# A change to a kernel

A Trainium2 kernel in Tile. Each change is traced through the code before it is run; then its result is given, and at the end why.

## The inputs

From the reference program:

~~~python
D_MODEL = 1024
BATCH = 1
SEQ = 512
DEPTH = 2
N_EVEN = (DEPTH + 1) // 2
N_ODD = DEPTH // 2
ROPE_THETA = 10000.0
NORM_EPS = 1e-6
Q_BLOCK = 128
HG_W = D_MODEL // 2
HGRN_HEAD_DIM = 128
HGRN_HEADS = HG_W // HGRN_HEAD_DIM
HGRN_CHUNK = 64
MLA_NOPE_DIM = 128
MLA_ROPE_DIM = 64
MLA_V_DIM = 128
MLA_HEADS = (D_MODEL - HG_W) // MLA_V_DIM
MLA_Q_LORA = 3 * D_MODEL // 8
MLA_KV_LORA = D_MODEL // 4
MLA_QK_DIM = MLA_NOPE_DIM + MLA_ROPE_DIM
MLA_SCALE = MLA_QK_DIM ** -0.5
AB_SIZES = (HG_W,) * 5 + (MLA_Q_LORA, MLA_KV_LORA, MLA_ROPE_DIM)
AB_IN = sum(AB_SIZES)
AB_SPLITS = tuple(int(s) for s in np.cumsum(AB_SIZES)[:-1])
AB_MIX = HG_W + MLA_HEADS * MLA_V_DIM
DIFF_HEAD_DIM = 64
DIFF_HEADS = D_MODEL // (2 * DIFF_HEAD_DIM)
DIFF_SCALE = DIFF_HEAD_DIM ** -0.5
C_IN = 3 * D_MODEL
FFN_HIDDEN = ((8 * D_MODEL + 3 * 256 - 1) // (3 * 256)) * 256
kernel_name = 'hgrn2_mla_diffattn_hybrid_encoder'
F32 = jnp.float32
_drawn_inputs = setup_inputs
def setup_inputs(seed: int = 0) -> dict:
    key = jax.random.key(seed)
    ks = jax.random.split(key, 22)
    def w(i, shape, fan_in):
        return jax.random.normal(ks[i], shape, F32) * (fan_in ** -0.5)
    def gain(i, shape):
        return 1.0 + 0.02 * jax.random.normal(ks[i], shape, F32)
    return {
        'x': jax.random.normal(ks[0], (BATCH, SEQ, D_MODEL), F32),
        'norm_attn': gain(1, (DEPTH, D_MODEL)),
        'norm_ffn': gain(2, (DEPTH, D_MODEL)),
        'ffn_w_gate': w(3, (DEPTH, D_MODEL, FFN_HIDDEN), D_MODEL),
        'ffn_w_up': w(4, (DEPTH, D_MODEL, FFN_HIDDEN), D_MODEL),
        'ffn_w_down': w(5, (DEPTH, FFN_HIDDEN, D_MODEL), FFN_HIDDEN),
        'ab_w_in': w(6, (N_EVEN, D_MODEL, AB_IN), D_MODEL),
        'hgrn_lower_bound': 0.5 * jax.random.normal(ks[7], (2, N_EVEN + 1, HG_W), F32),
        'hgrn_out_norm': gain(8, (N_EVEN, HG_W)),
        'mla_q_norm': gain(9, (N_EVEN, MLA_Q_LORA)),
        'mla_w_uq': w(10, (N_EVEN, MLA_Q_LORA, MLA_HEADS * MLA_QK_DIM), MLA_Q_LORA),
        'mla_kv_norm': gain(11, (N_EVEN, MLA_KV_LORA)),
        'mla_w_ukv': w(12, (N_EVEN, MLA_KV_LORA, MLA_HEADS * (MLA_NOPE_DIM + MLA_V_DIM)), MLA_KV_LORA),
        'ab_w_out': w(13, (N_EVEN, AB_MIX, D_MODEL), AB_MIX),
        'c_w_in': w(14, (N_ODD, D_MODEL, C_IN), D_MODEL),
        'diff_lambda_q1': 0.1 * jax.random.normal(ks[15], (N_ODD, DIFF_HEAD_DIM), F32),
        'diff_lambda_k1': 0.1 * jax.random.normal(ks[16], (N_ODD, DIFF_HEAD_DIM), F32),
        'diff_lambda_q2': 0.1 * jax.random.normal(ks[17], (N_ODD, DIFF_HEAD_DIM), F32),
        'diff_lambda_k2': 0.1 * jax.random.normal(ks[18], (N_ODD, DIFF_HEAD_DIM), F32),
        'diff_out_norm': gain(19, (N_ODD, 2 * DIFF_HEAD_DIM)),
        'c_w_out': w(20, (N_ODD, D_MODEL, D_MODEL), D_MODEL),
        'final_norm': gain(21, (D_MODEL,)),
    }
def setup_inputs(seed=0):
    import zlib
    import numpy as np
    out = dict(_drawn_inputs(seed))
    spreads = {}
    factors = {'hgrn_out_norm': 34.011,
     'mla_q_norm': 8.0,
     'mla_kv_norm': 8.0,
     'diff_lambda_k2': 3.996,
     'diff_out_norm': 31.93,
     'final_norm': 7.573,
     'norm_ffn': 8.0}
    for name, (base, spread) in spreads.items():
        noise = np.random.default_rng([zlib.crc32(name.encode()), seed]).standard_normal(out[name].shape)
        drawn = base * np.exp(spread * noise) if base else spread * noise
        out[name] = __import__('jax').numpy.asarray(drawn.astype(out[name].dtype))
    for name, factor in factors.items():
        out[name] = (out[name] * factor).astype(out[name].dtype)
    return out
~~~

## The kernel

This version passes the check below. Parts that the changes do not touch are left out, as marked.

~~~python
import math
from contextlib import ExitStack
import numpy as np
import concourse.bass as bass
import concourse.tile as tile
from concourse import mybir
F32 = mybir.dt.float32
F32R = mybir.dt.float32r
U8 = mybir.dt.uint8
AF = mybir.ActivationFunctionType
ALU = mybir.AluOpType
AX = mybir.AxisListType
T = 512
D = 1024
FFN = 2816
NB = 4
EPS = 1e-6
HD = 128
MLA_SCALE = 192 ** -0.5
DIFF_SCALE = 64 ** -0.5
LAMBDA_INIT = 0.8 - 0.6 * math.exp(-0.3)
GROUPS = [(0, 8), (8, 8), (16, 6)]
VA, VF, VO, VQ, VKV, VD, VL = 0, 16, 32, 36, 39, 41, 42
NV = 58
def ap(t, off, dims):
    a = t[:]
    return bass.AP(a.tensor, a.offset + off, [list(a.ap[0])] + [list(d) for d in dims])
# ... lines 28 to 39 left out
    for hp in range(4):
# ... lines 41 to 47 left out
def ffn_plan(l):
    plan = []
    for g0, gn in GROUPS:
# ... lines 51 to 59 left out
    return plan
def drain(gen):
    while True:
        try:
            next(gen)
        except StopIteration as e:
            return e.value
def weave(*threads):
    state = [[0.0, 1.0 / n, g] for g, n in threads]
    while state:
        t = min(state, key=lambda s: s[0])
        try:
            next(t[2])
            t[0] += t[1]
        except StopIteration:
            state.remove(t)
TWO = [(0, 128), (128, 128)]
class Kernel:
    def __init__(self, ctx, tc, ins, out):
        self.tc, self.nc, self.ins, self.out = tc, tc.nc, ins, out
        self.const = ctx.enter_context(tc.tile_pool(name="const", bufs=1))
        self.pool = ctx.enter_context(tc.tile_pool(name="work", bufs=1))
        self.wp = ctx.enter_context(tc.tile_pool(name="weights", bufs=1))
        self.psum = ctx.enter_context(tc.tile_pool(name="psum", bufs=1, space=bass.MemoryType.PSUM))
# ... lines 84 to 95 left out
    def name(self, s):
        self.n += 1
        return f"{s}{self.n}"
    def s2(self, name, dt=F32):
        return self.pool.tile([128, 512], dt, tag="s2", name=self.name(name), bufs=18)
    def s4(self, name, dt=F32):
        return self.pool.tile([128, 2, 512], dt, tag="s4", name=self.name(name), bufs=19)
    def s8(self, name, dt=F32):
        return self.pool.tile([128, 4, 512], dt, tag="s8", name=self.name(name), bufs=6)
    def small(self, name, n, dt=F32):
        return self.pool.tile([128, n], dt, tag=f"small{n}", name=self.name(name), bufs=8)
    def mm(self, name="mm"):
        return self.psum.tile([128, 512], F32, tag="mm", name=self.name(name), bufs=2)
    def at(self, name="at"):
        return self.psum.tile([128, 512], F32, tag="at", name=self.name(name), bufs=6)
    def operand(self, n=8):
        store = {}
        def get(k):
            if k // 2 not in store:
                store[k // 2] = (self.s4("oph", F32R), self.s4("opl", F32R))
            return tuple(t[:, k % 2, :] for t in store[k // 2])
        return get
    def _load(self):
# ... lines 119 to 122 left out
        raw = self.wp.tile([128, 1024], F32, tag="raw", name=self.name("raw"), bufs=2)
# ... lines 124 to 139 left out
    def _split(self):
# ... lines 141 to 145 left out
        _, _, kn, _, cn = self.plan[i]
        n = kn * cn
        raw = self.raws.pop(i)
        hi = self.wp.tile([128, 1024], F32R, tag="whi", name=self.name("whi"), bufs=4)
        lo = self.wp.tile([128, 1024], F32R, tag="wlo", name=self.name("wlo"), bufs=4)
# ... lines 151 to 155 left out
    def weight(self, *key, ahead=2):
        i = self.n_used
        assert self.plan[i] == key, (self.plan[i], key)
        self.n_used += 1
        while self.n_split <= min(i + ahead, len(self.plan) - 1):
            self._split()
        _, _, kn, _, cn = key
        hi, lo = self.splits.pop(i)
        return tuple(t[:, :kn * cn].rearrange("p (k n) -> p k n", k=kn) for t in (hi, lo))
    def mm3(self, ps, lhs, rhs, first, last):
        mm = self.nc.tensor.matmul
        mm(ps, lhsT=lhs[0], rhs=rhs[0], start=first, stop=False)
        mm(ps, lhsT=lhs[0], rhs=rhs[1], start=False, stop=False)
        mm(ps, lhsT=lhs[1], rhs=rhs[0], start=False, stop=last)
    def hi_lo(self, src, hi, lo, scale=None):
        nc = self.nc
        if scale is None:
            nc.scalar.copy(hi, src)
            nc.vector.tensor_sub(lo, src, hi.bitcast(F32))
        else:
            nc.scalar.activation(hi, src, AF.Copy, scale=scale)
            nc.vector.scalar_tensor_tensor(lo, src, scale, hi.bitcast(F32), ALU.mult, ALU.subtract)
    def features(self, w, cols, ks, xop, bank=None):
        outs = [(bank or self.mm)() for _ in TWO]
        k_all = [k for k0, kn in ks for k in range(k0, k0 + kn)]
        for k0, kn in ks:
            wt = self.weight(w, k0, kn, cols, 256)
            for ps, (off, n) in zip(outs, TWO):
                for k in range(k0, k0 + kn):
                    self.mm3(ps[:], tuple(v[:, k - k0, off:off + n] for v in wt), xop(k),
                             k == k_all[0], k == k_all[-1])
                    if (k - k0) % 2 == 1 and not (k == k_all[-1] and ps is outs[-1]):
                        yield
        return outs
    def values(self, w, cols, xop, r):
        V = self.s4("v")
        wt = [self.weight(w, k, 4, cols, 256, ahead=a) for k, a in ((0, 2), (4, 1))]
        for b2 in range(2):
            ps = self.mm()
            for i in range(2):
                b = 2 * b2 + i
                for k in range(8):
                    self.mm3(ps[:, 256 * i:256 * i + 256], tuple(v[:, b * 128:(b + 1) * 128] for v in xop(k)),
                             tuple(v[:, k % 4, :] for v in wt[k // 4]), k == 0, k == 7)
                    if k % 4 == 3 and (i, k) != (1, 7):
                        yield
            for i in range(2):
                b = 2 * b2 + i
                self.nc.scalar.activation(V[:, b2, 256 * i:256 * i + 256], ps[:, 256 * i:256 * i + 256], AF.Copy,
                                          scale=r[:, b:b + 1])
            yield
        return V
    def token_rsqrt(self, ss, n):
        nc = self.nc
        m = self.small("ms", 4)
        nc.vector.tensor_scalar(m[:], ss, 1.0 / n, EPS, ALU.mult, ALU.add)
        r = self.small("rt", 4)
        nc.gpsimd.tensor_tensor(out=r[:], in0=m[:], in1=self.mhalf[:], op=ALU.pow)
        return r
    def spread(self, r):
        nc = self.nc
        ps = self.at("bc")
        for b in range(NB):
            nc.tensor.matmul(ps[:, b * 128:(b + 1) * 128], lhsT=r[:, b:b + 1].broadcast_to([128, 128]),
                             rhs=self.ident, start=True, stop=True)
        R = self.s2("R")
        nc.scalar.copy(R[:], ps[:])
        return R
    def sum_squares(self, sqs):
        nc = self.nc
        ps = self.at("ss")
        for b in range(NB):
            for i, s in enumerate(sqs):
                nc.tensor.matmul(ps[:, b:b + 1], lhsT=s[:, b * 128:(b + 1) * 128], rhs=self.ones[:, 0:1],
                                 start=i == 0, stop=i == len(sqs) - 1)
        return ps[:, 0:NB]
    def rms(self, sqs, n):
        r = self.token_rsqrt(self.sum_squares(sqs), n)
        return r, self.spread(r)
    def square(self, src):
        s = self.s2("sq")
        self.nc.scalar.activation(s[:], src, AF.Square)
        return s
    def back(self, o, scale):
        nc = self.nc
        n = self.s2("on")
        nc.vector.tensor_mul(n[:].rearrange("p (b v) -> p b v", b=NB), o[:].rearrange("p (b v) -> p b v", b=NB),
                             scale[:].unsqueeze(2).broadcast_to([128, NB, 128]))
        ps = self.at("ot")
        for b in range(NB):
            sl = slice(b * 128, (b + 1) * 128)
            nc.tensor.transpose(out=ps[:, sl], in_=n[:, sl], identity=self.ident)
        return ps
    def head_rsqrt(self, o):
        ss = self.small("hss", 4)
        for b in range(NB):
            sl = slice(b * 128, (b + 1) * 128)
            self.nc.scalar.activation(self.junk[:], o[:, sl], AF.Square, accum_out=ss[:, b:b + 1])
        return self.token_rsqrt(ss[:], HD)
    def load_x(self):
        xs = [self.s8("xs"), self.s8("xs")]
        for b in range(NB):
            self.nc.sync.dma_start(ap(xs[b // 2], 1024 * (b % 2), [[1, 1024]]),
                                   self.ins["x"][0, b * 128:(b + 1) * 128, :])
        return xs
    def x_block(self, xs, k):
        ps = self.at("xt")
        for b in range(NB):
            self.nc.tensor.transpose(out=ps[:, b * 128:(b + 1) * 128],
                                     in_=ap(xs[b // 2], 1024 * (b % 2) + 128 * k, [[1, 128]]), identity=self.ident)
        return ps
    def setup(self):
        nc, ins = self.nc, self.ins
        c = self.const
        cst = c.tile([128, 1152], F32, name="cst")
        self.mask = c.tile([128, 7, 128], U8, name="mask")
        self.vec = c.tile([128, NV], F32, name="vec")
        self.junk = c.tile([128, 128], F32, name="junk")
        self.ones = c.tile([128, 4], F32, name="ones")
        self.mhalf = c.tile([128, 4], F32, name="mhalf")
        self.ident, self.cos, self.sin = cst[:, 0:128], cst[:, 128:640], cst[:, 640:1152]
        nc.vector.memset(self.ones[:], 1.0)
        nc.vector.memset(self.mhalf[:], -0.5)
# ... lines 279 to 302 left out
        self.lb = c.tile([128, 2, 4], F32, name="lb")
        self.oml = c.tile([128, 2, 4], F32, name="oml")
        self.omlc = c.tile([128, 2, 4], F32, name="omlc")
        m = c.tile([128, 2, 4], F32, name="lbm")
        e = c.tile([128, 2, 2, 4], F32, name="lbe")
# ... lines 308 to 316 left out
        pr = c.tile([128, 2, 64], F32, name="lampr")
        lv = lam4[:, 0:256].rearrange("p (a b n) -> p a b n", a=2, b=2)
        nc.vector.tensor_mul(pr[:], lv[:, :, 0, :], lv[:, :, 1, :])
        le = c.tile([128, 2], F32, name="lame")
        nc.vector.tensor_reduce(le[:], pr[:], axis=AX.X, op=ALU.add)
        nc.scalar.activation(le[:], le[:], AF.Exp)
        self.neglam = c.tile([128, 1], F32, name="neglam")
        nc.vector.tensor_sub(self.neglam[:], le[:, 1:2], le[:, 0:1])
        nc.vector.tensor_scalar_add(self.neglam[:], self.neglam[:], -LAMBDA_INIT)
        self.dgain = c.tile([128, 1], F32, name="dgain")
        nc.vector.tensor_scalar_mul(self.dgain[:], self.vec[:, VD:VD + 1], 1.0 - LAMBDA_INIT)
        xg = self.operand()
        ss = self.small("ss", 4)
# ... lines 330 to 333 left out
        for k in range(8):
            ps = self.x_block(xs, k)
            self.hi_lo(ps[:], *xg(k), scale=self.vec[:, VA + k:VA + k + 1])
        return xg, self.token_rsqrt(ss[:], D)
    def x(self, k):
        return self.xT[k // 4][:, k % 4, :]
    def reload_x(self):
        xs = self.load_x()
        self.xT = [self.s8("xT"), self.s8("xT")]
        for k in range(8):
            ps = self.x_block(xs, k)
            self.nc.scalar.copy(self.x(k), ps[:])
            yield
    def residual(self, j, ps, gain, xg, acc):
        nc = self.nc
        nc.vector.tensor_add(self.x(j), self.x(j), ps)
        if xg is None:
            return
        self.hi_lo(self.x(j), *xg(j), scale=self.vec[:, gain + j:gain + j + 1])
        s = self.square(self.x(j))
        if len(acc) == 0 or j >= 6:
            acc.append(s)
        else:
            nc.gpsimd.tensor_add(acc[0][:], acc[0][:], s[:])
    def projection(self, w, ks, op, gain=None, xg=None, acc=None):
        for jp in range(4):
            outs = yield from self.features(w, 256 * jp, ks, op)
            for i, ps in enumerate(outs):
                self.residual(2 * jp + i, ps[:], gain, xg, acc)
    def gates(self, p, R, r, xg, st):
        nc = self.nc
        V = yield from self.values("ab_in", 1536 + 256 * p, xg, r)
        st += [dict(F=self.s4("F"), QK=self.s8("QK"), V=V) for _ in range(2)]
        for d, base in ((0, 512), (1, 1024)):
            outs = yield from self.features("ab_in", base + 256 * p, ((0, 4), (4, 4)), xg)
            for i, ps in enumerate(outs):
                h = 2 * p + i
                z = self.s2("z")
                nc.vector.tensor_mul(z[:], ps[:], R[:])
                sp = self.s2("sp")
                nc.scalar.activation(sp[:], z[:], AF.Sigmoid)
                nc.scalar.activation(z[:], z[:], AF.Sigmoid, scale=-1.0)
                f, k = st[i]["F"][:, d, :], st[i]["QK"][:, 3 * d, :]
                nc.vector.tensor_scalar(f, sp[:], self.oml[:, d, h:h + 1], self.lb[:, d, h:h + 1], ALU.mult, ALU.add)
                nc.vector.tensor_scalar_mul(k, z[:], self.omlc[:, d, h:h + 1])
        for nm, base in (("q", 0), ("g", 2048)):
            outs = yield from self.features("ab_in", base + 256 * p, ((0, 4), (4, 4)), xg)
            for i, ps in enumerate(outs):
                z = self.s2("z")
                nc.vector.tensor_mul(z[:], ps[:], R[:])
                s = self.s2(nm)
                nc.scalar.activation(s[:], z[:], AF.Sigmoid)
                nc.gpsimd.tensor_mul(s[:], z[:], s[:])
                st[i][nm] = s
                if nm == "q":
                    nc.vector.tensor_mul(st[i]["QK"][:, 2, :], s[:], st[i]["F"][:, 0, :])
                    nc.vector.tensor_mul(st[i]["QK"][:, 1, :], s[:], st[i]["F"][:, 1, :])
    def hgrn(self, h, st, oa):
        nc = self.nc
        F, QK, V, q, g = (st[n] for n in ("F", "QK", "V", "q", "g"))
        AT = self.s8("AT")
        diag = ap(AT, 0, [[640, 4], [1, 128]])
        kk = self.s2("kk")
        nc.gpsimd.tensor_add(kk[:], QK[:, 0, :], QK[:, 3, :])
        ps = self.at("lv")
# ... lines 399 to 403 left out
        def level(m, kc, qc):
            ps = self.at("lv")
            for b in range(NB):
                sl = slice(b * 128, (b + 1) * 128)
                nc.tensor.matmul(ps[:, sl], lhsT=kc[:, sl], rhs=qc[:, sl], start=True, stop=True)
            mk = self.mask[:, m.bit_length() - 1, :].unsqueeze(1).broadcast_to([128, NB, 128])
            nc.vector.copy_predicated(diag, mk, ps[:].rearrange("p (b t) -> p b t", b=NB))
        m, todo = 1, None
        while m <= 64:
# ... lines 413 to 419 left out
            if todo is not None:
                level(*todo)
            todo = (m, kc, qc)
            m *= 2
            yield
        ps = self.at("lv")
        for b in range(NB):
            ks, qs = (0, 2) if b % 2 == 0 else (3, 1)
            o = b ^ 1
            nc.tensor.matmul(ps[:, b * 128:(b + 1) * 128], lhsT=QK[:, ks, b * 128:(b + 1) * 128],
                             rhs=QK[:, qs, o * 128:(o + 1) * 128], start=True, stop=True)
        self.merge(F, QK, 128)
        level(*todo)
        nc.scalar.copy(ap(AT, 128, [[1280, 2], [384, 2], [1, 128]]),
                       ps[:].rearrange("p (a b t) -> p a b t", a=2, b=2))
        yield
        for half, (ks, qs) in enumerate(((0, 2), (3, 1))):
            ps = self.at("lv")
            t0 = 256 * (1 - half)
            for i in range(2):
                b = 2 * half + i
                nc.tensor.matmul(ps[:, 256 * i:256 * i + 256], lhsT=QK[:, ks, b * 128:(b + 1) * 128],
                                 rhs=QK[:, qs, t0:t0 + 256], start=True, stop=True)
            nc.scalar.copy(AT[:, 2 * half:2 * half + 2, t0:t0 + 256],
                           ps[:].rearrange("p (b t) -> p b t", b=2))
        yield
        po = self.at("o")
        for t in range(NB):
            for s in range(NB):
                c0 = 256 * (s % 2) + 128 * (h % 2)
                nc.tensor.matmul(po[:, t * 128:(t + 1) * 128], lhsT=AT[:, s, t * 128:(t + 1) * 128],
                                 rhs=V[:, s // 2, c0:c0 + 128], start=s == 0, stop=s == NB - 1)
        r = self.head_rsqrt(po)
        yield
        yield
        ps = self.back(po, r)
        o = self.s2("oh")
        nc.vector.scalar_tensor_tensor(o[:], ps[:], self.vec[:, VO + h:VO + h + 1], g[:], ALU.mult, ALU.mult)
        self.hi_lo(o[:], *oa(h))
        yield
    def merge(self, F, QK, m):
        nc = self.nc
        n = 256 // m
        for slot, half, other in ((2, 1, 0), (0, 0, 1)):
            v = ap(QK, 512 * slot + half * m, [[512, 2], [2 * m, n], [1, m]])
            f = ap(F, other * m, [[512, 2], [2 * m, n], [0, m]])
            nc.vector.tensor_mul(v, v, f)
        if m < 128:
            f = ap(F, 0, [[512, 2], [2 * m, n]])
            nc.gpsimd.tensor_mul(f, f, ap(F, m, [[512, 2], [2 * m, n]]))
    def rope(self, src, hi, lo):
        nc = self.nc
        sw = self.s2("sw")
        for i in range(4):
            nc.scalar.dma_start(sw[32 * i:32 * i + 32, :], src[32 * (i ^ 1):32 * (i ^ 1) + 32, :])
        def rest():
            nc.gpsimd.tensor_mul(src[:], src[:], self.cos)
            nc.vector.tensor_mul(sw[:], sw[:], self.sin)
            nc.vector.tensor_add(sw[:], src[:], sw[:])
            self.hi_lo(sw[:], hi, lo)
        return rest
    def later(self, gen, *todo, steps=5):
        i = 0
        while True:
            try:
                next(gen)
            except StopIteration as e:
                value = e.value
                break
            i += 1
            if i == steps:
                for f in todo:
                    f()
            yield
        if i < steps:
            for f in todo:
                f()
        return value
    def softmax(self, ps, scale):
        nc = self.nc
        m = self.small("mx", 1)
        nc.vector.reduce_max(m[:], ps, axis=AX.X)
        nc.vector.tensor_scalar_mul(m[:], m[:], -scale)
        p = self.s2("p")
        l = self.small("l", 1)
        nc.scalar.activation(p[:], ps, AF.Exp, bias=m[:], scale=scale, accum_out=l[:])
        return p, l
    def turned(self, a):
        nc = self.nc
        ps = self.at("pt")
        for s in range(NB):
            nc.tensor.transpose(out=ps[:, s * 128:(s + 1) * 128], in_=a[:, s * 128:(s + 1) * 128], identity=self.ident)
        pt = self.s2("pt")
        nc.scalar.copy(pt[:], ps[:])
        return pt
    def attend(self, pt, V, c0, po, tb):
        for s in range(NB):
            c = 256 * (s % 2) + c0
            self.nc.tensor.matmul(po[:, tb * 128:(tb + 1) * 128], lhsT=pt[:, s * 128:(s + 1) * 128],
                                  rhs=V[:, s // 2, c:c + 128], start=s == 0, stop=s == NB - 1)
    def pipeline(self, units, *stages):
        state = {}
        for i in range(len(units) + stages[-1][0]):
            for delay, stage in reversed(stages):
                if 0 <= i - delay < len(units):
                    u = units[i - delay]
                    state[u] = stage(u, state.get(u))
                    if state[u] is not None:
                        yield
    def latents(self, R, xg, st):
        nc = self.nc
        store = [self.s4("lat", F32R) for _ in range(5)]
        parts = [(t[:, 0, :], t[:, 1, :]) for t in store]
        sqs = []
        def evac(i, ps):
            z = self.s2("z")
            nc.vector.tensor_mul(z[:], ps[:], R[:])
            sqs.append(self.square(z[:]))
            self.hi_lo(z[:], *parts[i], scale=self.vec[:, VQ + i:VQ + i + 1])
        full = ((0, 4), (4, 4))
        o0 = yield from self.features("ab_in", 2560, full, xg)
        evac(0, o0[0])
        evac(1, o0[1])
        o1 = yield from self.features("ab_in", 2816, full, xg)
        evac(2, o1[0])
        evac(3, o1[1])
        pkv, pkr = yield from self.features("ab_in", 3072, full, xg)
        _, Rq = self.rms(sqs[0:3], 384)
        evac(4, pkv)
        kz = self.s2("kz")
        nc.vector.tensor_mul(kz[:], pkr[:], R[:])
        kr = self.s4("kr", F32R)
        todo = [self.rope(kz, kr[:, 0, :], kr[:, 1, :])]
        st["kr"] = kr
        wq = [self.weight("uq", k, 1, 0, 768, ahead=a) for k, a in ((0, 2), (1, 1), (2, 0))]
        st["qr"], st["qn"] = [], []
        for p in range(2):
            ps = self.mm()
            for k in range(3):
                self.mm3(ps[:], tuple(w[:, 0, 512 + 128 * p:640 + 128 * p] for w in wq[k]), parts[k], k == 0, k == 2)
            z = self.s2("z")
            nc.vector.tensor_mul(z[:], ps[:], Rq[:])
            t = self.s4("qr", F32R)
            todo.append(self.rope(z, t[:, 0, :], t[:, 1, :]))
            st["qr"].append(t)
            yield
        r_kv, Rkv = self.rms(sqs[3:5], 256)
        for h in range(4):
            ps = self.mm()
            for k in range(3):
                self.mm3(ps[:], tuple(w[:, 0, 128 * h:128 * h + 128] for w in wq[k]), parts[k], k == 0, k == 2)
            z = self.s2("z")
            nc.vector.tensor_mul(z[:], ps[:], Rq[:])
            t = self.s4("qn", F32R)
            self.hi_lo(z[:], t[:, 0, :], t[:, 1, :])
            st["qn"].append(t)
            if todo:
                todo.pop(0)()
            yield
        wkv = [self.weight("ukv", k, 1, 0, 1024, ahead=a) for k, a in ((0, 1), (1, 1))]
        st["V"] = [self.s4("v"), self.s4("v")]
        for b in range(NB):
            ps = self.mm()
            for k in range(2):
                wv = tuple(w[:, 0, :].rearrange("p (h c) -> p h c", h=4)[:, :, 128:256] for w in wkv[k])
                xv = tuple(v[:, b * 128:(b + 1) * 128] for v in parts[3 + k])
                self.mm3(ps[:], xv, wv, k == 0, k == 1)
            for p in range(2):
                nc.scalar.activation(st["V"][p][:, b // 2, 256 * (b % 2):256 * (b % 2) + 256],
                                     ps[:, 256 * p:256 * p + 256], AF.Copy, scale=r_kv[:, b:b + 1])
            yield
        st["kn"] = []
        for h in range(4):
            ps = self.mm()
            for k in range(2):
                self.mm3(ps[:], tuple(w[:, 0, 256 * h:256 * h + 128] for w in wkv[k]), parts[3 + k], k == 0, k == 1)
            z = self.s2("z")
            nc.vector.tensor_mul(z[:], ps[:], Rkv[:])
            t = self.s4("kn", F32R)
            self.hi_lo(z[:], t[:, 0, :], t[:, 1, :])
            st["kn"].append(t)
            yield
    def mla_heads(self, st, op):
        nc = self.nc
        heads = {}
        def score(u, _):
            h, tb = u
            kr, qr, qn, kn = st["kr"], st["qr"][h // 2], st["qn"][h], st["kn"][h]
            rs = slice(64 * (h % 2), 64 * (h % 2) + 64)
            if tb == 0:
                heads[h] = self.small("ls", 4)
            sl = slice(tb * 128, (tb + 1) * 128)
            ps = self.at("sc")
            self.mm3(ps[:], (qn[:, 0, sl], qn[:, 1, sl]), (kn[:, 0, :], kn[:, 1, :]), True, False)
            self.mm3(ps[:], (qr[rs, 0, sl], qr[rs, 1, sl]), (kr[rs, 0, :], kr[rs, 1, :]), False, True)
            p, l = self.softmax(ps[:], MLA_SCALE)
            nc.vector.reciprocal(heads[h][:, tb:tb + 1], l[:])
            return p
        def turn(u, p):
            return self.turned(p)
        def values(u, pt):
            h, tb = u
            if tb == 0:
                self.po = self.at("o")
            self.attend(pt, st["V"][h // 2], 128 * (h % 2), self.po, tb)
            return self.po
        def end(u, po):
            h, tb = u
            if tb < NB - 1:
                return None
            ps = self.back(po, heads[h])
            self.hi_lo(ps[:], *op(4 + h))
            return po
        return self.pipeline([(h, tb) for h in range(4) for tb in range(NB)], (0, score), (2, turn), (3, values), (4, end))
    def ffn_hidden(self, l, g0, gn, xg, stats):
        nc = self.nc
        hop = self.operand()
        full = ((0, 4), (4, 4))
        for b in range(0, gn, 2):
            pg = yield from self.features(f"gate{l}", 128 * (g0 + b), full, xg)
            if self.R is None:
                self.R = self.rms(stats, D)[1]
            R = self.R
            zs = []
            for i in range(2):
                z = self.s2("z")
                nc.vector.tensor_mul(z[:], pg[i][:], R[:])
                nc.scalar.activation(z[:], z[:], AF.Silu)
                zs.append(z)
            pu = yield from self.features(f"up{l}", 128 * (g0 + b), full, xg, self.at)
            for i in range(2):
                u = self.s2("u")
                nc.vector.tensor_mul(u[:], pu[i][:], R[:])
                nc.vector.tensor_mul(u[:], u[:], zs[i][:])
                self.hi_lo(u[:], *hop(b + i))
        return hop
    def ffn0(self, xg, stats):
        acc, new = [], None
        self.R = None
        for g0, gn in GROUPS:
            h = drain(self.ffn_hidden(0, g0, gn, xg, stats))
            if g0 + gn == FFN // 128:
                new = self.operand()
            ks = [(g0 + k, min(4, gn - k)) for k in range(0, gn, 4)]
            drain(self.projection("down0", ks, lambda k: h(k - g0), VA + 8, new, acc))
        return new, acc
    def ffn1(self, xg, stats):
        nc = self.nc
        self.R = None
        xt = None
        for gi, (g0, gn) in enumerate(GROUPS):
            h = drain(self.ffn_hidden(1, g0, gn, xg, stats))
            if xt is None:
                xt = [self.s8("xt"), self.s8("xt")]
# ... lines 674 to 676 left out
                def tok(b, c0=0, n=1024):
                    return ap(xt[b // 2], 1024 * (b % 2) + c0, [[1, n]])
# ... lines 679 to 685 left out
            for ch in range(2):
                final = gi == len(GROUPS) - 1
                if not final or ch == 0:
# ... lines 689 to 697 left out
                    continue
                ws = [self.weight("down1", g0 + k0, 2, 512 * ch, 512) for k0 in range(0, gn, 2)]
                for b in range(NB):
                    ss = self.small("fss", 2)
                    j0 = self.s2("junk")
                    nc.scalar.activation(j0[:], tok(b, 0, 512), AF.Square, accum_out=ss[:, 0:1])
                    ps = self.mm()
                    for k in range(gn):
# ... lines 706 to 708 left out
                    j1 = self.s2("junk")
                    nc.scalar.activation(j1[:], tok(b, 512, 512), AF.Square, accum_out=ss[:, 1:2])
                    m = self.small("fm", 1)
                    nc.vector.tensor_add(m[:], ss[:, 0:1], ss[:, 1:2])
                    nc.vector.tensor_scalar(m[:], m[:], 1.0 / D, EPS, ALU.mult, ALU.add)
                    r = self.small("fr", 1)
                    nc.gpsimd.tensor_tensor(out=r[:], in0=m[:], in1=self.mhalf[:, 0:1], op=ALU.pow)
                    nc.vector.scalar_tensor_tensor(tok(b), tok(b), r[:], gain, ALU.mult, ALU.mult)
                    nc.sync.dma_start(self.out[0, b * 128:(b + 1) * 128, :], tok(b))
    def diff_inputs(self, hp, xg, stats, st):
        nc = self.nc
        st += [dict(qk=self.s8("qk", F32R)) for _ in range(2)]
        todo = []
        for j, base in enumerate((0, 1024)):
            outs = yield from self.later(self.features("c_in", base + 256 * hp, ((0, 4), (4, 4)), xg), *todo)
            if self.R is None:
                self.r, self.R = self.rms(stats, D)
            todo = []
            for i, ps in enumerate(outs):
                z = self.s2("z")
                nc.vector.tensor_mul(z[:], ps[:], self.R[:])
                qk = st[i]["qk"]
                todo.append(self.rope(z, qk[:, 2 * j, :], qk[:, 2 * j + 1, :]))
        st[0]["V"] = st[1]["V"] = yield from self.later(self.values("c_in", 2048 + 256 * hp, xg, self.r), *todo, steps=4)
    def diff_heads(self, hp, sts, op):
        nc = self.nc
        def score(u, _):
            i, tb = u
            qk = sts[i]["qk"]
            sl = slice(tb * 128, (tb + 1) * 128)
            pss = [self.at("sc"), self.at("sc")]
            for (a, b), first, last in (((0, 2), True, False), ((0, 3), False, False), ((1, 2), False, True)):
                for c in range(2):
                    rs = slice(64 * c, 64 * c + 64)
                    nc.tensor.matmul(pss[c][:], lhsT=qk[rs, a, sl], rhs=qk[rs, b, :], start=first, stop=last)
            (p1, l1), (p2, l2) = (self.softmax(ps[:], DIFF_SCALE) for ps in pss)
            nc.vector.reciprocal(l1[:], l1[:])
            nc.vector.reciprocal(l2[:], l2[:])
            nc.vector.tensor_scalar(p2[:], p2[:], l2[:], self.neglam[:], ALU.mult, ALU.mult)
            nc.vector.scalar_tensor_tensor(p1[:], p1[:], l1[:], p2[:], ALU.mult, ALU.add)
            return p1
        def turn(u, p):
            return self.turned(p)
        def values(u, pt):
            i, tb = u
            if tb == 0:
                self.po = self.at("o")
            self.attend(pt, sts[i]["V"], 128 * i, self.po, tb)
            if tb < NB - 1:
                return self.po
            return self.po, self.head_rsqrt(self.po)
        def end(u, s):
            i, tb = u
            if tb < NB - 1:
                return None
            ps = self.back(*s)
            self.hi_lo(ps[:], *op(2 * hp + i), scale=self.dgain[:])
            return s
        return self.pipeline([(i, tb) for i in range(2) for tb in range(NB)], (0, score), (2, turn), (3, values), (4, end))
    def chain(self, *gens):
        for g in gens:
            yield from g
    def layer0(self, xg, r):
        R = self.spread(r)
        op = self.operand()
        heads, lat = [], {}
        s0, s1 = [], []
        drain(self.gates(0, R, r, xg, s0))
        weave((self.gates(1, R, r, xg, s1), 40), (self.hgrn(0, s0[0], op), 13), (self.hgrn(1, s0[1], op), 13))
        weave((self.latents(R, xg, lat), 38), (self.hgrn(2, s1[0], op), 13), (self.hgrn(3, s1[1], op), 13))
        weave((self.mla_heads(lat, op), 52),
              (self.chain(self.reload_x(), self.projection("ab_out", [(0, 4)], op)), 26))
        new, acc = self.operand(), []
        drain(self.projection("ab_out", [(4, 4)], op, VF, new, acc))
        return new, acc
    def layer1(self, xg, stats):
        self.R = None
        op = self.operand()
        st = [[] for _ in range(4)]
        drain(self.diff_inputs(0, xg, stats, st[0]))
        for hp in range(4):
            heads = self.diff_heads(hp, st[hp], op)
            if hp < 3:
                weave((self.diff_inputs(hp + 1, xg, stats, st[hp + 1]), 24), (heads, 26))
            else:
                weave((self.projection("c_out", [(0, 4), (4, 2)], op), 30), (heads, 26))
        new, acc = self.operand(), []
        drain(self.projection("c_out", [(6, 2)], op, VF + 8, new, acc))
        return new, acc
    def run(self):
        xg, r = self.setup()
        xg, stats = self.layer0(xg, r)
        xg, stats = self.ffn0(xg, stats)
        xg, stats = self.layer1(xg, stats)
        self.ffn1(xg, stats)
def tables():
    inv = (1.0 / (np.float32(10000.0) ** (np.arange(0, 64, 2, dtype=np.float32) / np.float32(64)))).astype(np.float32)
    ang = np.arange(T, dtype=np.float32)[:, None] * inv[None, :]
    cos, sin = np.cos(ang).astype(np.float32), np.sin(ang).astype(np.float32)
    p = np.arange(128)
    sign = np.where(p % 64 < 32, -1.0, 1.0).astype(np.float32)
    x = p[:, None] ^ p[None, :]
    masks = [((x >= m) & (x < 2 * m)).astype(np.float32) for m in (1, 2, 4, 8, 16, 32, 64)]
    table = [np.eye(128, dtype=np.float32), cos[:, p % 32].T, sign[:, None] * sin[:, p % 32].T] + masks
    return np.ascontiguousarray(np.concatenate(table, axis=1))
def hybrid_encoder(tc, ins, out):
    with ExitStack() as ctx:
        Kernel(ctx, tc, ins, out).run()
_INS = ['x', 'norm_attn', 'norm_ffn', 'ffn_w_gate', 'ffn_w_up', 'ffn_w_down', 'ab_w_in', 'hgrn_lower_bound',
# ... lines 818 to 820 left out
_OUTS = [((1, 512, 1024), 'float32')]
def kernel(**inputs):
# ... lines 823 to 831 left out
    for name, a in given.items():
        arrays[f"in_{name}_dram"] = a
        args[name] = nc.dram_tensor(f"in_{name}_dram", a.shape, _mybir.dt.from_np(a.dtype), kind="ExternalInput").ap()
    outs = []
    for i, (shape, dtype) in enumerate(_OUTS):
        dt = _mybir.dt.from_np(_np.dtype(dtype))
        outs.append(nc.dram_tensor(f"out_{i}_dram", shape, dt, kind="ExternalOutput").ap())
# ... lines 839 to 844 left out
~~~

## The check

Each version is built for the chip and then run in the instruction-level simulator with its race detector on. The run must end, and the outputs must be finite and agree with the reference within bounds. A version can fail by a data race, a semaphore race, a deadlock, NaN or inf, wrong values, a read of memory that it has not written, or a refusal by the build. The simulator fills memory that was never written with NaN and refuses most reads of bytes that still belong to an earlier tile. Tile gives a tile its slot at its first write; tiles of one tag take their slots in the order in which the code first writes them, while other ready work may be reordered; a deadlock over slots is found when the kernel is built.

## Change 1, to the kernel above

~~~diff
--- before.py
+++ after.py
@@ -230,28 +230,28 @@
                                  start=i == 0, stop=i == len(sqs) - 1)
         return ps[:, 0:NB]
     def rms(self, sqs, n):
-        r = self.token_rsqrt(self.sum_squares(sqs), n)
-        return r, self.spread(r)
+        return self.token_rsqrt(self.sum_squares(sqs), n)
     def square(self, src):
         s = self.s2("sq")
         self.nc.scalar.activation(s[:], src, AF.Square)
         return s
-    def back(self, o, scale):
-        nc = self.nc
+    def scaled(self, o, scale):
         n = self.s2("on")
-        nc.vector.tensor_mul(n[:].rearrange("p (b v) -> p b v", b=NB), o[:].rearrange("p (b v) -> p b v", b=NB),
-                             scale[:].unsqueeze(2).broadcast_to([128, NB, 128]))
+        self.nc.vector.tensor_mul(n[:].rearrange("p (b v) -> p b v", b=NB), o[:].rearrange("p (b v) -> p b v", b=NB),
+                                  scale[:].unsqueeze(2).broadcast_to([128, NB, 128]))
+        return n
+    def back(self, n):
         ps = self.at("ot")
         for b in range(NB):
             sl = slice(b * 128, (b + 1) * 128)
-            nc.tensor.transpose(out=ps[:, sl], in_=n[:, sl], identity=self.ident)
+            self.nc.tensor.transpose(out=ps[:, sl], in_=n[:, sl], identity=self.ident)
         return ps
-    def head_rsqrt(self, o):
+    def head_squares(self, o):
         ss = self.small("hss", 4)
         for b in range(NB):
             sl = slice(b * 128, (b + 1) * 128)
             self.nc.scalar.activation(self.junk[:], o[:, sl], AF.Square, accum_out=ss[:, b:b + 1])
-        return self.token_rsqrt(ss[:], HD)
+        return ss
     def load_x(self):
         xs = [self.s8("xs"), self.s8("xs")]
         for b in range(NB):
@@ -363,6 +363,9 @@
     def gates(self, p, R, r, xg, st):
         nc = self.nc
         V = yield from self.values("ab_in", 1536 + 256 * p, xg, r)
+        if not R:
+            R.append(self.spread(r))
+        R, = R
         st += [dict(F=self.s4("F"), QK=self.s8("QK"), V=V) for _ in range(2)]
         for d, base in ((0, 512), (1, 1024)):
             outs = yield from self.features("ab_in", base + 256 * p, ((0, 4), (4, 4)), xg)
@@ -449,10 +452,10 @@
                 c0 = 256 * (s % 2) + 128 * (h % 2)
                 nc.tensor.matmul(po[:, t * 128:(t + 1) * 128], lhsT=AT[:, s, t * 128:(t + 1) * 128],
                                  rhs=V[:, s // 2, c0:c0 + 128], start=s == 0, stop=s == NB - 1)
-        r = self.head_rsqrt(po)
+        n = self.scaled(po, self.token_rsqrt(self.head_squares(po)[:], HD))
         yield
         yield
-        ps = self.back(po, r)
+        ps = self.back(n)
         o = self.s2("oh")
         nc.vector.scalar_tensor_tensor(o[:], ps[:], self.vec[:, VO + h:VO + h + 1], g[:], ALU.mult, ALU.mult)
         self.hi_lo(o[:], *oa(h))
@@ -495,15 +498,14 @@
             for f in todo:
                 f()
         return value
-    def softmax(self, ps, scale):
+    def softmax(self, ps, scale, l):
         nc = self.nc
         m = self.small("mx", 1)
         nc.vector.reduce_max(m[:], ps, axis=AX.X)
         nc.vector.tensor_scalar_mul(m[:], m[:], -scale)
         p = self.s2("p")
-        l = self.small("l", 1)
-        nc.scalar.activation(p[:], ps, AF.Exp, bias=m[:], scale=scale, accum_out=l[:])
-        return p, l
+        nc.scalar.activation(p[:], ps, AF.Exp, bias=m[:], scale=scale, accum_out=l)
+        return p
     def turned(self, a):
         nc = self.nc
         ps = self.at("pt")
@@ -543,8 +545,9 @@
         o1 = yield from self.features("ab_in", 2816, full, xg)
         evac(2, o1[0])
         evac(3, o1[1])
-        pkv, pkr = yield from self.features("ab_in", 3072, full, xg)
-        _, Rq = self.rms(sqs[0:3], 384)
+        rs = []
+        pkv, pkr = yield from self.later(self.features("ab_in", 3072, full, xg),
+                                         lambda: rs.append(self.rms(sqs[0:3], 384)), steps=4)
         evac(4, pkv)
         kz = self.s2("kz")
         nc.vector.tensor_mul(kz[:], pkr[:], R[:])
@@ -557,13 +560,16 @@
             ps = self.mm()
             for k in range(3):
                 self.mm3(ps[:], tuple(w[:, 0, 512 + 128 * p:640 + 128 * p] for w in wq[k]), parts[k], k == 0, k == 2)
+            if p == 0:
+                Rq = self.spread(rs[0])
+            else:
+                r_kv = self.rms(sqs[3:5], 256)
             z = self.s2("z")
             nc.vector.tensor_mul(z[:], ps[:], Rq[:])
             t = self.s4("qr", F32R)
             todo.append(self.rope(z, t[:, 0, :], t[:, 1, :]))
             st["qr"].append(t)
             yield
-        r_kv, Rkv = self.rms(sqs[3:5], 256)
         for h in range(4):
             ps = self.mm()
             for k in range(3):
@@ -575,6 +581,8 @@
             st["qn"].append(t)
             if todo:
                 todo.pop(0)()
+            if h == 3:
+                Rkv = self.spread(r_kv)
             yield
         wkv = [self.weight("ukv", k, 1, 0, 1024, ahead=a) for k, a in ((0, 1), (1, 1))]
         st["V"] = [self.s4("v"), self.s4("v")]
@@ -612,8 +620,9 @@
             ps = self.at("sc")
             self.mm3(ps[:], (qn[:, 0, sl], qn[:, 1, sl]), (kn[:, 0, :], kn[:, 1, :]), True, False)
             self.mm3(ps[:], (qr[rs, 0, sl], qr[rs, 1, sl]), (kr[rs, 0, :], kr[rs, 1, :]), False, True)
-            p, l = self.softmax(ps[:], MLA_SCALE)
-            nc.vector.reciprocal(heads[h][:, tb:tb + 1], l[:])
+            l = heads[h][:, tb:tb + 1]
+            p = self.softmax(ps[:], MLA_SCALE, l)
+            nc.vector.reciprocal(l, l)
             return p
         def turn(u, p):
             return self.turned(p)
@@ -622,23 +631,27 @@
             if tb == 0:
                 self.po = self.at("o")
             self.attend(pt, st["V"][h // 2], 128 * (h % 2), self.po, tb)
-            return self.po
-        def end(u, po):
+            return self.scaled(self.po, heads[h]) if tb == NB - 1 else self.po
+        def end(u, n):
             h, tb = u
             if tb < NB - 1:
                 return None
-            ps = self.back(po, heads[h])
+            ps = self.back(n)
             self.hi_lo(ps[:], *op(4 + h))
-            return po
-        return self.pipeline([(h, tb) for h in range(4) for tb in range(NB)], (0, score), (2, turn), (3, values), (4, end))
+            return n
+        return self.pipeline([(h, tb) for h in range(4) for tb in range(NB)], (0, score), (2, turn), (3, values), (5, end))
     def ffn_hidden(self, l, g0, gn, xg, stats):
         nc = self.nc
         hop = self.operand()
         full = ((0, 4), (4, 4))
         for b in range(0, gn, 2):
-            pg = yield from self.features(f"gate{l}", 128 * (g0 + b), full, xg)
+            gate = self.features(f"gate{l}", 128 * (g0 + b), full, xg)
             if self.R is None:
-                self.R = self.rms(stats, D)[1]
+                rs = []
+                pg = yield from self.later(gate, lambda: rs.append(self.rms(stats, D)), steps=5)
+                self.R = self.spread(rs[0])
+            else:
+                pg = yield from gate
             R = self.R
             zs = []
             for i in range(2):
@@ -719,10 +732,12 @@
         nc = self.nc
         st += [dict(qk=self.s8("qk", F32R)) for _ in range(2)]
         todo = []
+        if self.R is None:
+            todo.append(lambda: setattr(self, "r", self.rms(stats, D)))
         for j, base in enumerate((0, 1024)):
             outs = yield from self.later(self.features("c_in", base + 256 * hp, ((0, 4), (4, 4)), xg), *todo)
             if self.R is None:
-                self.r, self.R = self.rms(stats, D)
+                self.R = self.spread(self.r)
             todo = []
             for i, ps in enumerate(outs):
                 z = self.s2("z")
@@ -730,52 +745,65 @@
                 qk = st[i]["qk"]
                 todo.append(self.rope(z, qk[:, 2 * j, :], qk[:, 2 * j + 1, :]))
         st[0]["V"] = st[1]["V"] = yield from self.later(self.values("c_in", 2048 + 256 * hp, xg, self.r), *todo, steps=4)
-    def diff_heads(self, hp, sts, op):
-        nc = self.nc
+    def diff_heads(self, sts, op, need):
+        nc = self.nc
+        ls, pos = {}, {}
         def score(u, _):
-            i, tb = u
-            qk = sts[i]["qk"]
+            h, tb = u
+            if tb == 0:
+                need(h // 2)
+                ls[h] = self.small("ls", 4)
+            qk = sts[h // 2][h % 2]["qk"]
             sl = slice(tb * 128, (tb + 1) * 128)
             pss = [self.at("sc"), self.at("sc")]
             for (a, b), first, last in (((0, 2), True, False), ((0, 3), False, False), ((1, 2), False, True)):
                 for c in range(2):
                     rs = slice(64 * c, 64 * c + 64)
                     nc.tensor.matmul(pss[c][:], lhsT=qk[rs, a, sl], rhs=qk[rs, b, :], start=first, stop=last)
-            (p1, l1), (p2, l2) = (self.softmax(ps[:], DIFF_SCALE) for ps in pss)
-            nc.vector.reciprocal(l1[:], l1[:])
+            l1, l2 = ls[h][:, tb:tb + 1], self.small("l", 1)
+            p1 = self.softmax(pss[0][:], DIFF_SCALE, l1)
+            p2 = self.softmax(pss[1][:], DIFF_SCALE, l2[:])
             nc.vector.reciprocal(l2[:], l2[:])
-            nc.vector.tensor_scalar(p2[:], p2[:], l2[:], self.neglam[:], ALU.mult, ALU.mult)
-            nc.vector.scalar_tensor_tensor(p1[:], p1[:], l1[:], p2[:], ALU.mult, ALU.add)
+            nc.vector.tensor_scalar(l2[:], l2[:], l1, self.neglam[:], ALU.mult, ALU.mult)
+            nc.vector.scalar_tensor_tensor(p1[:], p2[:], l2[:], p1[:], ALU.mult, ALU.add)
             return p1
         def turn(u, p):
             return self.turned(p)
         def values(u, pt):
-            i, tb = u
+            h, tb = u
             if tb == 0:
-                self.po = self.at("o")
-            self.attend(pt, sts[i]["V"], 128 * i, self.po, tb)
+                pos[h] = self.at("o")
+            po = pos[h]
+            self.attend(pt, sts[h // 2][h % 2]["V"], 128 * (h % 2), po, tb)
             if tb < NB - 1:
-                return self.po
-            return self.po, self.head_rsqrt(self.po)
-        def end(u, s):
-            i, tb = u
+                return po
+            ss, l = self.head_squares(po), ls[h]
+            nc.vector.reciprocal(l[:], l[:])
+            nc.vector.tensor_mul(ss[:], ss[:], l[:])
+            nc.vector.tensor_mul(ss[:], ss[:], l[:])
+            r = self.token_rsqrt(ss[:], HD)
+            nc.vector.tensor_mul(r[:], r[:], l[:])
+            return self.scaled(po, r)
+        def end(u, n):
+            h, tb = u
             if tb < NB - 1:
                 return None
-            ps = self.back(*s)
-            self.hi_lo(ps[:], *op(2 * hp + i), scale=self.dgain[:])
-            return s
-        return self.pipeline([(i, tb) for i in range(2) for tb in range(NB)], (0, score), (2, turn), (3, values), (4, end))
+            ps = self.back(n)
+            self.hi_lo(ps[:], *op(h), scale=self.dgain[:])
+            return n
+        return self.pipeline([(h, tb) for h in range(8) for tb in range(NB)],
+                             (0, score), (2, turn), (3, values), (5, end))
     def chain(self, *gens):
         for g in gens:
             yield from g
     def layer0(self, xg, r):
-        R = self.spread(r)
+        R = []
         op = self.operand()
-        heads, lat = [], {}
+        lat = {}
         s0, s1 = [], []
         drain(self.gates(0, R, r, xg, s0))
         weave((self.gates(1, R, r, xg, s1), 40), (self.hgrn(0, s0[0], op), 13), (self.hgrn(1, s0[1], op), 13))
-        weave((self.latents(R, xg, lat), 38), (self.hgrn(2, s1[0], op), 13), (self.hgrn(3, s1[1], op), 13))
+        weave((self.latents(R[0], xg, lat), 38), (self.hgrn(2, s1[0], op), 13), (self.hgrn(3, s1[1], op), 13))
         weave((self.mla_heads(lat, op), 52),
               (self.chain(self.reload_x(), self.projection("ab_out", [(0, 4)], op)), 26))
         new, acc = self.operand(), []
@@ -785,13 +813,18 @@
         self.R = None
         op = self.operand()
         st = [[] for _ in range(4)]
-        drain(self.diff_inputs(0, xg, stats, st[0]))
-        for hp in range(4):
-            heads = self.diff_heads(hp, st[hp], op)
-            if hp < 3:
-                weave((self.diff_inputs(hp + 1, xg, stats, st[hp + 1]), 24), (heads, 26))
-            else:
-                weave((self.projection("c_out", [(0, 4), (4, 2)], op), 30), (heads, 26))
+        done = []
+        def inputs():
+            for hp in range(4):
+                yield from self.diff_inputs(hp, xg, stats, st[hp])
+                done.append(hp)
+            yield from self.projection("c_out", [(0, 4), (4, 2)], op)
+        work = inputs()
+        def need(hp):
+            while hp not in done:
+                next(work)
+        need(0)
+        weave((work, 3 * 22 + 24), (self.diff_heads(st, op, need), 32 * 3 + 8 + 6))
         new, acc = self.operand(), []
         drain(self.projection("c_out", [(6, 2)], op, VF + 8, new, acc))
         return new, acc
~~~

### Trace

1. The hunks in order.
- `rms` returns only the token vector; `spread` moves to the callers (tag `at`, one bank, plus `s2`).
- `back` is split into `scaled` (`s2`) and `back` (`at`); `head_rsqrt` becomes `head_squares` (`small4`).
- `gates` takes a list `R` and fills it after `values`.
- `hgrn` scales before its two yields.
- `softmax` writes its sum into a passed column.
- `latents` moves `rms` and `spread` among its matmuls.
- `mla_heads` and `diff_heads` end at delay 5 rather than 4.
- `ffn_hidden` and `diff_inputs` run `rms` inside `later`.
- `diff_heads` covers all 8 heads in one pipeline, with `need`.
- `layer1` weaves one generator `work` (inputs for hp 0 to 3, then `c_out`) against the heads.

2. `gates`: is R set before use? On the first call `R=[]`, so `R.append(self.spread(r))` runs, and `R, = R` rebinds only the local name. The list keeps one tile, so gates(1) skips the append. `latents(R[0], ...)` is evaluated after both. Closed by that append.

3. `latents`: the features call at 3072 yields 7 times, so `steps=4` fires inside it. `sqs` then holds four squares (evac 0 to 3), enough for `sqs[0:3]`. `rs[0]` is read at p == 0, later in the code. `r_kv` uses `sqs[3:5]`, whose fifth entry comes from `evac(4, pkv)` before the p loop. `Rkv` is made at h == 3, before the `kn` loop. All names are written first.

4. `mla_heads`: the accumulator goes to `heads[h][:, tb:tb+1]`, then `reciprocal(l, l)` in place. `scaled` runs at tb == 3, delay 3, so i = 4h+6; the score of tb 3 was at i = 4h+3, so all four columns are written. The next `po` starts at i = 4h+7, after the scale was issued on the old one, and it is a separate tile. `_, n` reaches `end` at 4h+8. Sound.

5. `diff_heads` arithmetic: l2 becomes neglam·L1/L2, and p1 becomes e1 + l2·e2, which is L1 times the old result. `ss` is multiplied by l twice, and `r` by l once, so the scale 1/L1 returns. The pointer operands are float32 [128,1] in SBUF. Values are right and the operands legal.

6. `need`: does `next(work)` re-enter a running generator? `weave` steps one thread at a time, so `work` is suspended while the heads run. No StopIteration can escape, because `done.append(hp)` for 3 precedes the projection's yields. Closed.

7. Now the order of `op`. `projection("c_out", [(0, 4), (4, 2)], op)` reads op(0) to op(5). Before the change, it was woven only with hp 3, after heads 0 to 5 had ended. Now it follows diff_inputs(3) directly in `inputs()`. The only guard is `need`, which makes the heads wait for the inputs; nothing makes `work` wait for the heads. Does the trace reach op(5) before head 5 writes it?

8. Yields of `work`. A full features call gives 2·2·2 − 1 = 7; two give 14. `values` gives 3 + 1 per b2, so 8. One `diff_inputs` is 22. `need(0)` stops at the first yield of diff_inputs(1). Counting nexts n after that: hp 1 is done at n = 22, hp 2 at 44, hp 3 at 66, and n = 66 also executes projection segment 1. Projection segments for jp = 0: 1 is ps0 with k 0,1; 2 is ps0 with k 2,3; 3 and 4 are ps1 with the same; 5 is ps0 with k 4,5. So op(5) is first read at n = 70.

9. Yields of the heads. Iterations 0 and 1 give 1 each, iteration 2 gives 2, later ones up to i = 31 give 3, plus one more for `end` at i = 4h+8. Stages run in reverse, end first. Head 4 ends at i = 24, head 5 at i = 28. Before i = 24 there are 4 + 63 + 4 = 71; before its score, 74. Before i = 28: 71 + 4 + 9 = 84. So `self.hi_lo(ps[:], *op(h), ...)` for h = 5 is the heads' 85th next.

10. The weave steps are 1/90 for work and 1/110 for heads.
- Score at i = 8: 22/110 = 0.2, so work has made 19 steps (the tie goes to work); 22 are needed, and `need(1)` pulls 3.
- Score at i = 16: 48/110, 40 steps, n = 43; `need(2)` pulls 1.
- Score at i = 24: 74/110, 61 steps, n = 65; `need(3)` pulls 1, n = 66.

Pulled steps do not advance the work counter in `state`, so work keeps its lead. After that score, heads stand at 75/110 = 0.682 and work at 61/90 = 0.678, so work goes next.

11. From there to the end of head 5, work must exceed 84/110 = 0.7636, that is 69 steps: 8 more nexts, n = 74, projection segment 9. The read at n = 70 happens with work going from 64/90 = 0.711, when the heads have had about 79 nexts, still short of 85. A tie taken differently shifts this by one step, not by four.

12. What does that read meet? `operand` groups pairs: `store[k // 2]`. The pair for 4 and 5 was created and its half 0 written by head 4's end at i = 24. Half 1, `t[:, 1, :]`, has no writer yet in code order. `mm3(ps[:], ..., xop(k), ...)` with k = 5 reads both hi and lo halves of it. Dependencies follow the order in which the code issues accesses, so the later `hi_lo` of head 5 becomes a write after this read and cannot feed it. The slot of tag `s4` was in use by earlier tiles (19 slots, much reused since layer 0), so those bytes hold an earlier tile's data or nothing.

13. Remaining places. `ffn_hidden`: `later(gate, ..., steps=5)` fires within 7 yields, and `rs[0]` is set before `spread`. `diff_inputs`: the lambda sets `self.r` at step 5, before `self.spread(self.r)`. `hgrn`: `n` is written before the two yields. The `small4` tiles now include `ls` across heads, at most two live next to `self.r` and three short ones, within 8. Parts of `hgrn` and `latents` are left out and do not touch this order.

14. Weighing: the arithmetic and renamed values hold. The premature read of op(5) is fixed by the order of the trace, so it occurs on every schedule. Finite wrong values or NaN would be later consequences; the refused read of half 1 should be met first.

Verdict before the run: it reads memory that it has not written, or goes out of bounds (chance of passing: 4 in 100).

### Result

The version read memory that it had not written, or went out of bounds.

~~~text
RuntimeError: Attempt to read data for sbuf tensor oph1328_7379 (id: 1001) accessed memory that's potentially conflicting with
  - oph860_4937 (line 102, 
~~~

## Trying a fix

Steps 7 to 12 found this: `work` reads `op(5)` before head 5 writes it. The message's `oph1328_7379` is a high tile of `operand`; `oph860_4937` conflicts with it, and line 102 is `s4`'s allocation. The message is cut there and names no index.

~~~diff
--- before.py
+++ after.py
@@ -746,5 +746,5 @@
                 todo.append(self.rope(z, qk[:, 2 * j, :], qk[:, 2 * j + 1, :]))
         st[0]["V"] = st[1]["V"] = yield from self.later(self.values("c_in", 2048 + 256 * hp, xg, self.r), *todo, steps=4)
-    def diff_heads(self, sts, op, need):
+    def diff_heads(self, sts, op, need, ended):
         nc = self.nc
         ls, pos = {}, {}
@@ -791,4 +791,5 @@
             ps = self.back(n)
             self.hi_lo(ps[:], *op(h), scale=self.dgain[:])
+            ended.append(h)
             return n
         return self.pipeline([(h, tb) for h in range(8) for tb in range(NB)],
@@ -814,9 +815,11 @@
         op = self.operand()
         st = [[] for _ in range(4)]
-        done = []
+        done, ended = [], []
         def inputs():
             for hp in range(4):
                 yield from self.diff_inputs(hp, xg, stats, st[hp])
                 done.append(hp)
+            while 5 not in ended:
+                yield
             yield from self.projection("c_out", [(0, 4), (4, 2)], op)
         work = inputs()
@@ -825,5 +828,5 @@
                 next(work)
         need(0)
-        weave((work, 3 * 22 + 24), (self.diff_heads(st, op, need), 32 * 3 + 8 + 6))
+        weave((work, 3 * 22 + 24), (self.diff_heads(st, op, need, ended), 32 * 3 + 8 + 6))
         new, acc = self.operand(), []
         drain(self.projection("c_out", [(6, 2)], op, VF + 8, new, acc))
~~~

`c_out` is now issued only after head 5's `hi_lo`, so every half it reads has a writer. Empty yields advance the counter of `work`, so `weave` still reaches the heads, and `need(3)` ends because `done.append(3)` comes first. By count, at most two `V` tiles and two pairs of `qk` stay live, within 19 and 6 slots. The risk left is a second fault hidden by the first, in values or in slot order. Chance of passing: 88 in 100.

The patched version passed the check.

The run confirms that holding the projection until head 5 ends removes the refused read and that no second fault shows; the patched version was not run on a chip. The patch cures the fault and keeps the single pipeline. It gives up a little overlap: the first four projection segments read op(0) to op(3) alone and now wait too. A wait between the groups `(0, 4)` and `(4, 2)` inside `projection` would spare them.

## Why change 1 failed

The rule that decides is the code's order: a read issued before its write cannot receive it, and Tile turns the later write into one that waits for the read. In the kernel before the change each `weave` ended before the next began, so heads 0 to 5 had written their operands before `projection` was started beside hp 3.

On a chip the matmul would consume stale bytes, by the same issue order (not run).

The trace in hindsight. Steps 7 to 12 decided it, from the missing guard to the unwritten half 1, and they hold. Step 12 left open whether half 1 held "an earlier tile's data or nothing"; the message points to an earlier `oph` tile. One clause of step 13 is false: it says that parts of `hgrn` and `latents` are left out, which is true of `hgrn` only, since `latents` is printed whole. The finding does not rest on the missing lines, and the patched version passed with the wait for head 5 as its one addition to the order.

To carry over. When separate interleavings are merged into one pair of generators, check the waits in both directions: for each operand one generator reads, find what holds it until the other has issued the writes of every half that it reads; where nothing does, count the nexts to both.
